# A change to a kernel

A Trainium2 kernel in raw Bass. Each change is traced through the code before it is run; then its result is given, and at the end why.

## The inputs

From the reference program:

~~~python
D_MODEL = 1024
BATCH = 1
SEQ = 256
DEPTH = 4
N_MIXERS = 3
N_SUBLAYERS = 3
N_MOD = 3
Q_BLOCK = 128
LN_EPS = 1e-5
RMS_EPS = 1e-6
DEEPNORM_ALPHA = (2.0 * DEPTH) ** 0.25
DEEPNORM_BETA = (8.0 * DEPTH) ** -0.25
FFN_HIDDEN = ((8 * D_MODEL // 3 + 255) // 256) * 256
FFN_RES_WEIGHT = 0.5
MLA_HEADS = D_MODEL // 128
MLA_Q_RANK = 3 * D_MODEL // 8
MLA_KV_RANK = D_MODEL // 4
MLA_NOPE_DIM = 128
MLA_ROPE_DIM = 64
MLA_V_DIM = 128
ROPE_THETA = 10000.0
DIFF_HEAD_DIM = 64
DIFF_HEADS = D_MODEL // (2 * DIFF_HEAD_DIM)
LAMBDA_STD = 0.1
SSM_INNER = 2 * D_MODEL
SSM_HEAD_DIM = 64
SSM_HEADS = SSM_INNER // SSM_HEAD_DIM
SSM_STATE = 128
SSM_GROUPS = 4
SSM_CONV = 4
SSM_CHUNK = 128
SSM_CONV_DIM = SSM_INNER + 2 * SSM_GROUPS * SSM_STATE
N_MLA_LAYERS = (DEPTH + 2) // 3
N_DIFF_LAYERS = (DEPTH + 1) // 3
N_SSM_LAYERS = DEPTH // 3
DEPTH_2 = 1
N_MEM = 256
GN_EPS = 1e-5
ATT_HEADS = 8
ATT_HEAD_DIM = 64
ATT_WIDTH = ATT_HEADS * ATT_HEAD_DIM
ROT_DIM = ATT_HEAD_DIM // 4
def setup_inputs(seed=0):
    out = dict(first_inputs(seed))
    for name, value in second_inputs(seed + 1).items():
        if name != "x":
            out[name + "_2"] = value
    return out
def setup_inputs(seed=0):
    import zlib
    import numpy as np
    out = dict(_drawn_inputs(seed))
    spreads = {}
    factors = {'mla_q_norm_g': 8.0,
     'mla_kv_norm_g': 8.0,
     'diff_lambda_q': 8.0,
     'diff_lambda_k': 8.0,
     'diff_subln_g': 8.0,
     'ssm_conv_b': 8.0,
     'ssm_d_skip': 8.0,
     'ssm_norm_g': 8.0,
     'ret_gn_g_2': 2.854}
    for name, (base, spread) in spreads.items():
        noise = np.random.default_rng([zlib.crc32(name.encode()), seed]).standard_normal(out[name].shape)
        drawn = base * np.exp(spread * noise) if base else spread * noise
        out[name] = __import__('jax').numpy.asarray(drawn.astype(out[name].dtype))
    for name, factor in factors.items():
        out[name] = (out[name] * factor).astype(out[name].dtype)
    return out
~~~

## The kernel

This version passes the check below. Parts that the changes do not touch are left out, as marked.

~~~python
import math
from contextlib import ExitStack
import numpy as np
import concourse.bass as bass
from concourse import mybir
F32 = mybir.dt.float32
F32R = mybir.dt.float32r
I32 = mybir.dt.int32
ACT = mybir.ActivationFunctionType
ALU = mybir.AluOpType
AX = mybir.AxisListType.X
ds = bass.ds
P = 128
D = 1024
DC = D // P
S = 256
ST = S // P
DEPTH = 4
SUB = 3
# ... lines 20 to 29 left out
MODU = 3 * D // 2
TWO_PI = 2 * math.pi
MLA_H, MLA_ROPE, QR, KVR = 8, 64, 384, 256
# ... lines 33 to 35 left out
def constants():
# ... lines 37 to 66 left out
    def tables(width, rot, theta):
        half = rot // 2
# ... lines 69 to 95 left out
        at, o = {}, 0
# ... lines 97 to 108 left out
def column(name, at=0):
# ... lines 110 to 136 left out
        self.kind, self.args = kind, args
        self.n = n
        self.lin = {}
# ... lines 140 to 142 left out
class Plan:
    def __init__(self, steps):
        self.steps, self.total = [], {}
        self.mods = SUB * DEPTH
# ... lines 147 to 150 left out
        self.lin = 0
# ... lines 152 to 174 left out
    def linear(self, st, name, loads, units=(1, 2), pairs=1):
# ... lines 176 to 180 left out
        st.lin[name] = g
# ... lines 182 to 207 left out
    def plan_xatt(self, st, w):
        self.cols(st, "q", w["q"], 0, D)
        self.cols(st, "k", w["kv"], 0, D)
        self.cols(st, "v", w["kv"], D, 2 * D)
# ... lines 212 to 215 left out
    def plan_mla(self, st, s, w):
        self.linear(st, "latent", [[("cols", w["in"], 0)], [("cols", w["in"], 256)],
                                   [("part", w["in"], 512, 0, 192), ("part", w["in"], 640, 192, 64)]])
        self.linear(st, "q", [[("q_up", w["q"], h, k) for k in range(3)] + [("q_up_rope", w["q"], h, k) for k in range(3)]
                              for h in range(0, MLA_H, 2)], (1, 1))
        self.linear(st, "kv", [[("rows2", w["kv"], h)] for h in range(0, MLA_H, 4)], (2, 2), pairs=2)
        self.project(st, w["out"], DC)
SEMS = sorted({k for v in SIGNALS.values() for k in v})
def walk(eng, g, turn, first=2, last=0):
    rounds = (g.n - first - last) // 4
    if rounds < 2:
        first, rounds = g.n, 0
    elif not last:
        first = g.n - 4 * rounds
    for i in range(first):
        turn(i, None)
    if rounds:
        with eng.Fori(0, rounds) as it:
            for i in range(first, first + 4):
                turn(i, it)
        for i in range(first + 4 * rounds, g.n):
            turn(i, None)
def program(nc, plan, A, out, first, second):
    steps = plan.steps
    NB = len(plan.blocks)
    ctx = ExitStack()
    with ctx:
        def sem(name):
            return ctx.enter_context(nc.semaphore(name))
# ... lines 245 to 247 left out
        def at(name, shape, offset, dt=F32):
            assert base <= offset and offset + 4 * int(np.prod(shape[1:])) <= base + 4 * 53200 - 64
            return nc.alloc_sbuf_tensor_at(name, shape, dt, offset=offset)
        def room(nbytes):
            o = top[0]
            top[0] += (nbytes + 31) // 32 * 32
            return o
        raw = [at(f"raw{i}", [P, SLOT], room(4 * SLOT)) for i in range(RAW)]
        whi = [at(f"whi{i}", [P, SLOT], room(4 * SLOT), F32R) for i in range(2)]
        wlo = [at(f"wlo{i}", [P, SLOT], room(4 * SLOT), F32R) for i in range(2)]
        o_ah, o_al, o_hh, o_hl = room(4 * FC * S), room(4 * FC * S), room(4 * DC * S), room(4 * DC * S)
        A_hi, A_lo = at("A_hi", [P, FC, S], o_ah, F32R), at("A_lo", [P, FC, S], o_al, F32R)
        H_hi, H_lo = at("H_hi", [P, DC, S], o_hh, F32R), at("H_lo", [P, DC, S], o_hl, F32R)
        ax = at("ax", [P, DC, S], room(4 * DC * S))
        o_z = room(4 * DC * S)
        z = at("z", [P, DC, S], o_z)
        o_hf = room(4 * DC * S)
        hf = at("hf", [P, DC, S], o_hf)
        o_s1 = room(4 * 16 * S)
        o_mod = room(4 * 2 * MODU)
        mod_w = at("mod_w", [P, 2, MODU], o_mod)
        crow = at("crow", [DC, P], room(4 * P))
        mod_first = [mod_w[:, 0, :], mod_w[:, 1, :]]
        mod_first += [at(f"mod_first{i}", [P, MODU], o)[:, :] for i, o in enumerate(
            (o_hh, o_hh + 4 * MODU, o_s1, o_s1 + 4 * MODU, o_ah + 4 * ST * D, o_ah + 4 * ST * D + 4 * MODU))]
        mod_acc = at("mod_acc", [P, 2, MODU], room(4 * 2 * MODU))
        K1 = at("K1", [P, first[2]], room(4 * first[2]))
        V = at("V", [P, VCOLS], room(4 * VCOLS))
        cond = at("cond", [P, DC], room(32))
        modc = at("modc", [P, 24], room(96))
        G1, B1, G2, B2, gw = (at(k, [P, DC], room(32)) for k in ("G1", "B1", "G2", "B2", "gw"))
        t8 = at("t8", [P, 2, DC], room(64))
        std = at("std", [P, 2, S], room(8 * S))
# ... lines 281 to 287 stand in the diff
        rows = at("rows", [P, 8, P], o_al)
        x_in = at("x_in", [P, ST, D], o_ah)
        x_out = at("x_out", [P, ST, D], o_s1)
        posi = at("posi", [P, S], o_al + 8192, I32)
# ... lines 292 to 302 left out
        stat = at("stat", [P, 4, 16], room(256))
# ... lines 304 to 318 left out
        dtb, alog = at("dtb", [P, SSM_H], room(128)), at("alog", [P, SSM_H], room(128))
        skiprow, dskip = at("skiprow", [P, SSM_H], room(128)), at("dskip", [P, 16], room(64))
# ... lines 321 to 323 left out
        assert 4 * second[2] + 4 * ST * D <= 8 * 2 * MODU
        assert top[0] <= base + 4 * 53200 - 64, top[0]
        ps = ctx.enter_context(nc.psum_tensor("ps", [P, 8, 512], F32))
        def kc(name, lo=0, hi=None):
            o, w = first[1][name]
            return K1[:, o + lo:o + (w if hi is None else hi)]
        def kc2(name, lo=0, hi=None):
            o, w = second[1][name]
            return K2[:, o + lo:o + (w if hi is None else hi)]
# ... lines 333 to 346 left out
        w_loaded = [sem(f"w_loaded{i}") for i in range(RAW)]
        w_hi, w_lo = sem("w_hi"), sem("w_lo")
        products = sem("products")
        banks_free = [sem("banks_free0"), sem("banks_free1")]
# ... lines 351 to 358 stand in the diff
            x = A[name]
            while len(x.shape) > 1:
                x = x.rearrange("a b -> (a b)") if len(x.shape) == 2 else x.rearrange("a b c -> a (b c)")
            return x.rearrange("(r p) -> r p", p=P)
        def init_loads():
# ... lines 364 to 371 left out
            for i in range(DEPTH):
# ... lines 373 to 383 left out
        def _(sp):
# ... lines 385 to 410 left out
            def load(b, it=None):
                if b >= RAW:
                    sp.wait_ge(w_lo, 2 * (b - RAW + 1) if it is None else 2 * (b - RAW + 1) + 8 * it)
                for kind, *a in plan.blocks[b]:
                    if kind == "cols":
                        w, c = a
                        a = [w, ds(c if it is None else it * 512 + c, 256)]
                    elif kind == "out":
                        w, j = a
                        a = [w, ds(2 * j if it is None else it * 8 + 2 * j, 2)]
                    sp.dma_start(*view(kind, b % RAW, *a)).then_inc(w_loaded[b % RAW], 16)
            def load_mod(sub, k, half, it=None):
                u = 16 * sub + 2 * k + half
                if u >= 2:
                    sp.wait_ge(mod_used, u - 1 if it is None else u - 1 + 2 * it)
                w = A["w_mod"][sub // SUB][:, sub % SUB * 3 * D + half * MODU:][:, 0:MODU]
                row = k * P if it is None else it * P + k * P
                sp.dma_start(mod_w[:, half, :], w[ds(row, P), :]).then_inc(mod_loaded[half], 16)
            for st in steps:
                if st.kind == "init":
# ... lines 431 to 433 left out
                    for u in range(2 * DC):
# ... lines 435 to 440 left out
                        if u >= ring:
                            sp.wait_ge(mod_used, u - ring + 1)
                        w = A["w_mod"][0][u // 2 * P:u // 2 * P + P, u % 2 * MODU:u % 2 * MODU + MODU]
                        sp.dma_start(mod_first[u % ring], w).then_inc(first_loaded[u % ring], 16)
                if st.kind == "ffn":
                    nxt = st.args[0] + 1
                    mods = nxt < min(SUB * DEPTH, plan.mods)
                    def turn_in(i, it):
                        if g.b + i >= 2:
                            load(g.b + i, it)
                        if mods and i >= 2 and i % 2:
                            load_mod(nxt, (i - 2) // 4, (i - 2) // 2 % 2, it)
                    g = st.lin["in"]
                    peeled = 6 if g.b < RAW else 2
                    walk(sp, g, turn_in, peeled)
                    def turn_out(i, it):
                        load(g.b + i, it)
                        if mods and i in (1, 3):
                            load_mod(nxt, 6, i // 2, it)
                    for half in range(2 * mods):
                        load_mod(nxt, 5, half)
                    g = st.lin["out"]
                    walk(sp, g, turn_out, 1, 2)
                    if st.args[0] == SUB * DEPTH - 1:
                        sp.wait_ge(s["mod_sum"], st.n["mod_sum"])
                        sp.dma_start(K2[:, :], second[0]).then_inc(second_loaded, 16)
                        sp.dma_start(mem[:, :, :], A["mem_2"][0].rearrange("(t p) d -> p t d", p=P)).then_inc(second_loaded, 16)
                if st.kind in ("mla", "diff", "ssm", "hyb", "xatt"):
                    nxt = st.args[0] + 1 if st.kind not in ("hyb", "xatt") else 10 ** 6
                    todo = [(nxt, k, half) for k in range(DC) for half in range(2)] if nxt < plan.mods else []
# ... lines 471 to 478 stand in the diff
                if st.kind == "store":
                    sp.wait_ge(s["out_ready"], st.n["out_ready"] + 1)
                    sp.dma_start(out[0].rearrange("(t p) d -> p t d", p=P), x_out[:, :, :]).then_inc(stored, 16)
                    sp.wait_ge(stored, 16)
        @block.gpsimd
# ... lines 484 to 507 stand in the diff
            def link(ins):
                step[0] += 1
                ins.then_inc(act_step, 1)
                act.wait_ge(act_step, step[0])
            def copy(dst, src):
                return nc.scalar.activation(dst, src, ACT.Copy)
            def convert(b, it=None, upb=0):
                if b >= NB:
                    return
                act.wait_ge(w_loaded[b % RAW], plan.load_at[b] if it is None else plan.load_at[b] + 16 * it)
                for h in range(2):
                    if b >= 2:
                        u = plan.used[b - 2][h]
                        act.wait_ge(products, u if it is None else 4 * upb * it + u)
                    copy(whi[b % 2][:, h * HALF:(h + 1) * HALF], raw[b % RAW][:, h * HALF:(h + 1) * HALF]).then_inc(w_hi, 1)
# ... lines 523 to 532 left out
            def attend(n, heads, scale, kind):
                maps = 2 if kind == "diff" else 1
                full = kind == "xatt"
                width = 512 if full else CW
                tiles = ((0, S), (S, 2 * S)) if full else ((0, P), (P, CW))
                def exps(h):
                    act.wait_ge(s["maxed"], n["maxed"] + h + 1)
                    for m in range(maps):
                        for t, (a, b) in enumerate(tiles):
                            src = ps[:, 4 + h % 2, a:b] if full else prob[:, h % 4, m * width + a:m * width + b]
                            i = nc.scalar.activation(prob[:, h % 4, m * width + a:m * width + b], src, ACT.Exp,
                                                     bias=stat[:, h % 4, 4 + 2 * m + t:5 + 2 * m + t], scale=scale,
                                                     accum_out=None if kind == "dilated" else stat[:, h % 4, 8 + 2 * m + t:9 + 2 * m + t])
                    i.then_inc(s["exped"], 1)
                def turned(h):
                    act.wait_ge(s["turned"], n["turned"] + h + 1)
                    if h >= 2:
                        act.wait_ge(s["mixed"], n["mixed"] + h - 1)
                    copy(probT[:, h % 2, 0:width], ps[:, turned_bank(h), 0:width]).then_inc(s["turned_out"], 1)
                def rounded(h):
                    act.wait_ge(s["mixed"], n["mixed"] + h + 1)
                    if kind == "xatt":
                        copy(H_hi[:, 2 * h:2 * h + 2, :], ps[:, mixed_bank(h), :].rearrange("p (c n) -> p c n", c=2)).then_inc(s["mixed_hi"], 1)
                    else:
                        copy(H_hi[:, h, :], ps[:, mixed_bank(h), 0:S]).then_inc(s["mixed_hi"], 1)
                for i in range(heads + 4):
                    if i < heads:
                        exps(i)
                    if 2 <= i < heads + 2:
                        turned(i - 2)
                    if i >= 4 and kind in ("mla", "xatt"):
                        rounded(i - 4)
            def act_init(st, n):
                act.wait_ge(s["c_turned"], 1)
                nc.scalar.activation(cond[:, :], ps[:, 3, 0:DC], ACT.Silu).then_inc(s["cond_ready"], 1)
# ... lines 568 to 579 left out
                nc.scalar.activation(cosm[:, :], ang[:, 1, :], ACT.Sin, bias=kc("misc", 3, 4), scale=-1.0).then_inc(s["rope_sin"], 1)
# ... lines 581 to 583 left out
            def act_ln(st, n):
# ... lines 585 to 590 left out
                nc.scalar.activation(std[:, 0, :], ps[:, 5, 0:S], ACT.Sqrt, bias=kc("misc", 1, 2), scale=1.0 / D).then_inc(s["std"], 1)
# ... lines 592 to 598 left out
            def act_ffn(st, n):
                g = st.lin["in"]
                def gate(i, it=None):
                    p = g.p + i
                    u = g.l + 2 * (i + 1)
                    act.wait_ge(products, u if it is None else 8 * it + u)
                    nc.scalar.activation(sg[:, i // 2 % 2], ps[:, bank(p):bank(p) + 2, 0:S], ACT.Silu)\
                        .then_inc(banks_free[p % 2], 1)
                def product_hi(j, it=None):
                    p = g.p + 2 * j + 1
                    v = plan.free_val[p]
                    act.wait_ge(banks_free[p % 2], v if it is None else 2 * it + v)
# ... lines 611 to 621 left out
            def projected(st):
                g = st.lin["out"]
                walk(act, g, lambda i, it: None if it is None and i == g.n - 1 else convert(g.b + i + 2, it, 2), 1, 2)
            def finish(g):
                convert(g.b + g.n + 1)
            def act_mla(st, n):
                g = st.lin["latent"]
                for j in range(3):
                    convert(g.b + j + 2)
                    evacuate(g, j, lat[:, 2 * j:2 * j + 2, :])
                    act.wait_ge(banks_free[(g.p + j) % 2], plan.free_val[g.p + j])
# ... lines 633 to 665 left out
            def fin_stats(n, i, scale, eps):
                act.wait_ge(s["fin_sum"], n["fin_sum"] + i + 1)
                nc.scalar.activation(z[:, 2 * i:2 * i + 2, :], ps[:, 4 + i, :].rearrange("p (c n) -> p c n", c=2), ACT.Sqrt,
                                     bias=kc("misc", eps, eps + 1), scale=scale).then_inc(s["fin_std"], 1)
# ... lines 670 to 685 left out
            def act_ssm(st, n):
                linear_evac(st.lin["z"], lambda j: Z[:, 2 * j:2 * j + 2, :], ACT.Silu)
                g = st.lin["xbc"]
                for j in range(g.n):
                    p = g.p + j
                    convert(g.b + j + 2)
                    act.wait_ge(banks_free[p % 2], plan.free_val[p])
# ... lines 693 to 722 left out
            def act_hyb(st, n):
# ... lines 724 to 729 left out
                attend(n, 8, 64.0 ** -0.5, "dilated")
# ... lines 731 to 739 left out
                projected(st)
            def act_mem(st, n):
# ... lines 742 to 745 left out
                nc.scalar.activation(tiny[:, 10:12], tiny[:, 8:10], ACT.Sqrt, bias=kc("misc", 2, 3), scale=1.0 / D).then_inc(s["mem_std"], 1)
            def act_xatt(st, n):
# ... lines 748 to 754 left out
                attend(n, XH, 256.0 ** -0.5, "xatt")
                projected(st)
            def act_pre(st, n):
# ... lines 758 to 763 left out
                nc.scalar.activation(std[:, 0, :], ps[:, 5, 0:S], ACT.Sqrt, bias=kc("misc", 2, 3), scale=1.0 / D).then_inc(s["std"], 1)
                split_h(n)
            def act_post(st, n):
# ... lines 767 to 775 left out
                nc.scalar.activation(std[:, 0, :], ps[:, 5, 0:S], ACT.Sqrt, bias=kc("misc", 2, 3), scale=1.0 / D).then_inc(s["std"], 1)
# ... lines 777 to 779 left out
            for st in steps:
                {"init": act_init, "ln": act_ln, "ln_last": act_ln, "ffn": act_ffn, "mla": act_mla, "diff": act_diff, "ssm": act_ssm,
# ... lines 782 to 784 left out
        def _(dve):
            step = [0]
            def link(ins):
                step[0] += 1
                ins.then_inc(dve_step, 1)
                dve.wait_ge(dve_step, step[0])
            tt, ts, stt = nc.vector.tensor_tensor, nc.vector.tensor_scalar, nc.vector.scalar_tensor_tensor
            def convert(b, it=None):
                if b >= NB:
                    return
                for h in range(2):
                    v = 2 * b + h + 1
# ... lines 797 to 802 stand in the diff
                    i, j = divmod(sub, SUB)
                    link(tt(modc[:, 0:16], ps[:, 6, 0:16], vcol(72 * i + 24 * j, 16), ALU.add))
                    link(ts(t8[:, 0, :], modc[:, 8:16], 1.0, None, ALU.add))
                    if sub:
                        g, b = vcol(LNG + 8 * (sub - 1), 8), vcol(LNB + 8 * (sub - 1), 8)
                        tt(G1[:, :], t8[:, 0, :], g, ALU.mult)
                        link(tt(t8[:, 1, :], t8[:, 0, :], b, ALU.mult))
                        tt(B1[:, :], t8[:, 1, :], modc[:, 0:8], ALU.add)
# ... lines 811 to 817 left out
                else:
                    nc.vector.tensor_copy(G2[:, :], vcol(LNG + 8 * (sub - 1), 8))
                    link(nc.vector.tensor_copy(B2[:, :], vcol(LNB + 8 * (sub - 1), 8)))
            def fold(n, ready):
                f = acc[:, 1:3, :]
                for q in range(1, 4):
                    dve.wait_ge(s[ready], n[ready] + q + 1)
                    link(tt(f, f if q > 1 else sq[:, 0:2, :], sq[:, 2 * q:2 * q + 2, :], ALU.add))
                tt(acc[:, 1, :], acc[:, 1, :], acc[:, 2, :], ALU.add).then_inc(s["folded"], 1)
            def gates(sub, n):
                dve.wait_ge(s["mod_sum"], n["mod_sum"] + 2)
                i, j = divmod(sub, SUB)
                link(tt(modc[:, 16:24], ps[:, 7, 0:8], vcol(72 * i + 24 * j + 16, 8), ALU.add))
                ts(gw[:, :], modc[:, 16:24], 1.0 if j == 1 else 0.5, None, ALU.mult)
            def residual():
                for c in range(DC):
                    i = ts(ax[:, c, :], z[:, c, :], G2[:, c:c + 1], B2[:, c:c + 1], ALU.mult, ALU.add)
                i.then_inc(s["ax_ready"], 1)
            def spread(n):
                for c in range(DC):
                    i = ts(hf[:, c, :], z[:, c, :], G1[:, c:c + 1], B1[:, c:c + 1], ALU.mult, ALU.add)
# ... lines 839 to 845 left out
            def dve_init(st, n):
                def modulation(u):
                    k, half = u // 2, u % 2
# ... lines 849 to 851 left out
                    if k == 0:
                        ts(mod_acc[:, half, :], w, cond[:, 0:1], None, ALU.mult).then_inc(mod_used, 1)
                        return
                    dve.wait_ge(mod_used, u - 1)
                    stt(mod_acc[:, half, :], w, cond[:, k:k + 1], mod_acc[:, half, :], ALU.mult, ALU.add).then_inc(mod_used, 1)
                dve.wait_ge(s["cond_ready"], 1)
# ... lines 858 to 863 left out
                link(ts(ang[:, 1, :], ang[:, 0, :], 1.0 / TWO_PI, magic, ALU.mult, ALU.add))
                link(ts(ang[:, 1, :], ang[:, 1, :], magic, None, ALU.subtract))
                c1, c2 = 6.28125, 0.0019350051879882812
                for c in (c1, c2, TWO_PI - c1 - c2):
                    link(stt(ang[:, 0, :], ang[:, 1, :], -c, ang[:, 0, :], ALU.mult, ALU.add))
# ... lines 869 to 874 left out
                nc.vector.tensor_reduce(tiny[:, 4:6], lamrow[:, 0:2, :], AX, ALU.add).then_inc(s["lam_sum"], 1)
# ... lines 876 to 882 left out
                convert(0)
                convert(1)
# ... lines 885 to 890 left out
            def dve_ln(st, n):
                sub = st.args[0]
                def running(c):
# ... lines 894 to 896 left out
                    tt(acc[:, 0, :], acc[:, 0, :] if c > 1 else z[:, 0, :], z[:, c, :], ALU.add).then_inc(s["zsum"], 1)
                g = steps[steps.index(st) - 1].lin["out"]
                for c in range(DC):
# ... lines 900 to 902 left out
                    stt(z[:, c, :], ybank(g, c), gw[:, c:c + 1], ax[:, c, :], ALU.mult, ALU.add).then_inc(s["z_ready"], 1)
# ... lines 904 to 909 left out
                for q in range(4):
                    r = slice(2 * q, 2 * q + 2)
                    stt(z[:, r, :], mean, -1.0 / D, z[:, r, :], ALU.mult, ALU.add).then_inc(s["centred"], 1)
                fold(n, "squared")
                if st.kind == "ln":
                    convert(g.b + g.n)
                coefficients(sub + 1, n)
# ... lines 917 to 920 left out
                if st.kind == "ln":
                    for q, lo in ((0, False), (1, False), (0, True), (2, False), (1, True), (3, False), (2, True), (3, True)):
                        if not lo:
                            for c in (2 * q, 2 * q + 1):
                                i = stt(hf[:, c, :], z[:, c, :], G1[:, c:c + 1], std[:, 1, :], ALU.mult, ALU.mult)
                            i.then_inc(s["hf"], 1)
                        else:
                            dve.wait_ge(s["h_hi"], n["h_hi"] + q + 1)
                            for c in (2 * q, 2 * q + 1):
                                i = stt(H_lo[:, c, :], hf[:, c, :], B1[:, c:c + 1], H_hi[:, c, :].bitcast(F32), ALU.add, ALU.subtract)
                            i.then_inc(s["h_lo"], 1)
                    convert(g.b + g.n + 1)
# ... lines 933 to 936 left out
                if st.kind == "ln":
                    gates(sub + 1, n)
                residual()
            def dve_ffn(st, n):
                g = st.lin["in"]
                def product(j, it=None):
                    p = g.p + 2 * j + 1
                    v = plan.free_val[p - 1]
                    dve.wait_ge(banks_free[(p - 1) % 2], v if it is None else 2 * it + v)
                    u = g.l + 4 * (j + 1)
                    dve.wait_ge(products, u if it is None else 8 * it + u)
                    tt(am[:, j % 2], sg[:, j % 2], ps[:, bank(p):bank(p) + 2, 0:S], ALU.mult).then_inc(banks_free[p % 2], 1)
                def product_lo(j, it=None):
                    v = n["a_hi"] + j + 1
                    dve.wait_ge(s["a_hi"], v if it is None else 2 * it + v)
                    r = slice(2 * j, 2 * j + 2) if it is None else ds(it * 4 + 2 * j, 2)
                    tt(A_lo[:, r, :], am[:, j % 2], A_hi[:, r, :].bitcast(F32), ALU.subtract).then_inc(s["a_lo"], 1)
                def turn(i, it=None):
                    convert(g.b + i + 2, it)
                    if i % 2 == 1:
# ... lines 957 to 969 stand in the diff
                tiles = ((0, S), (S, 2 * S)) if full else ((0, P), (P, CW))
                dve.wait_ge(s["ax_ready"], n["ax_ready"])
                def maxima(h):
                    b = h % 4
# ... lines 974 to 978 left out
                    else:
                        for m in range(maps):
                            src = ps[:, score_bank(h, m, maps), 0:CW]
                            mask = kc("causal") if kind != "dilated" else kc2("dil_add")
                            link(tt(prob[:, b, m * CW:(m + 1) * CW], src, mask, ALU.add))
# ... lines 984 to 987 left out
                    ts(stat[:, b, 4:4 + 2 * maps], stat[:, b, 0:2 * maps], -scale, None, ALU.mult).then_inc(s["maxed"], 1)
                def normal(h):
                    b = h % 4
                    dve.wait_ge(s["exped"], n["exped"] + h + 1)
                    if kind == "dilated":
                        for t, (x, y) in enumerate(tiles):
                            i = stt(prob[:, b, x:y], prob[:, b, x:y], 1.0, kc2("dil_times", x, y), ALU.mult, ALU.mult,
# ... lines 995 to 997 left out
                    if kind == "diff":
# ... lines 999 to 1001 left out
                    if kind == "diff":
                        link(i)
                        for t, (x, y) in enumerate(tiles):
                            i = stt(prob[:, b, x:y], prob[:, b, CW + x:CW + y], stat[:, b, 14 + t:15 + t], prob[:, b, x:y],
                                    ALU.mult, ALU.add)
                    i.then_inc(s["probs"], 1)
                def output(h):
                    if kind in ("mla", "xatt"):
# ... lines 1010 to 1018 left out
                    if kind == "diff":
# ... lines 1020 to 1023 left out
                for i in range(heads + 4):
                    if i < heads:
                        maxima(i)
                    if 1 <= i <= heads:
# ... lines 1028 to 1035 stand in the diff
                for c in range(5):
                    g = vcol(column("mla_q_norm_g", 3 * idx + c)) if c < 3 else vcol(column("mla_kv_norm_g", 2 * idx + c - 3))
                    i = stt(latn[:, c, :], lat[:, c, :], g, std[:, c // 3, :], ALU.mult, ALU.mult)
                    if c in (2, 4):
                        i.then_inc(s["lat_n"], 1)
                for i, (a, b) in enumerate(((0, 3), (3, 5))):
                    dve.wait_ge(s["lat_hi"], n["lat_hi"] + i + 1)
                    tt(A_lo[:, a:b, :], latn[:, a:b, :], A_hi[:, a:b, :].bitcast(F32), ALU.subtract).then_inc(s["lat_lo"], 1)
                dve.wait_ge(s["kr_rot"], n["kr_rot"] + 1)
# ... lines 1045 to 1052 stand in the diff
                for i in range(2):
                    dve.wait_ge(s["qr_rot"], n["qr_rot"] + i + 1)
                    if i:
                        dve.wait_ge(s["qr_ready"], n["qr_ready"] + i)
# ... lines 1057 to 1075 stand in the diff
                    r = slice(2 * i, 2 * i + 2)
                    link(nc.vector.reciprocal(z[:, r, :], z[:, r, :]))
                    stt(O1[:, r, :], O1[:, r, :], tiny[:, 1:2], z[:, r, :], ALU.mult, ALU.mult).then_inc(s["fin_n"], 1)
                    if i:
                        fin_low(n, i - 1)
# ... lines 1081 to 1087 stand in the diff
                    p = g.p + j
                    dve.wait_ge(products, g.l + (j + 1) * g.upb)
                    if j >= 2:
                        dve.wait_ge(s["conv_out"], n["conv_out"] + j - 1)
                    for d in range(4):
                        for c in range(2):
                            src, dst = ps[:, bank(p) + c, 0:S - d], conv[:, j % 2, c, d:S]
                            w = vcol(CONVW + 24 * (3 - d) + 2 * j + c)
                            if d == 0:
                                i = ts(dst, src, w, vcol(column("ssm_conv_b", 2 * j + c)), ALU.mult, ALU.add)
                            else:
                                i = stt(dst, src, w, dst, ALU.mult, ALU.add)
                            if d == 3 and c == 1:
                                i.then_inc(banks_free[p % 2], 1)
                            else:
                                step[0] += 1
                                i.then_inc(dve_step, 1)
                                if d or c:
                                    dve.wait_ge(dve_step, step[0] - 1)
                g = st.lin["dt"]
                convert(g.b + 2)
                dve.wait_ge(products, g.l + 1)
                dve.wait_ge(s["conv_out"], n["conv_out"] + 12)
                link(tt(dts[:, 0], ps[:, bank(g.p):bank(g.p) + 2, 0:SSM_H], dtb[:, :].unsqueeze(1).to_broadcast([P, 2, SSM_H]), ALU.add))
# ... lines 1112 to 1114 left out
                dve.wait_ge(banks_free[g.p % 2], plan.free_val[g.p])
                link(tt(dts[:, 5], dts[:, 4], dts[:, 3], ALU.add))
                stt(dts[:, 6], dts[:, 5], -1.0, alog[:, :].unsqueeze(1).to_broadcast([P, 2, SSM_H]), ALU.mult, ALU.mult).then_inc(s["adt"], 1)
# ... lines 1118 to 1130 left out
                def mixing(h):
# ... lines 1132 to 1134 left out
                    for t, (a, b) in enumerate(((0, S), (S, CW))):
                        i = stt(mixw[:, h % 2, a:b], dec[:, h % 2, a:b], dts[:, 5, t, h:h + 1], CB[:, h // 8, a:b], ALU.mult, ALU.mult)
                    i.then_inc(s["mixing"], 1)
                def output(c):
# ... lines 1139 to 1141 left out
                    link(stt(yt[:, c % 2, :], XC[:, c, :], dskip[:, c:c + 1], ps[:, 6 + c % 2, 0:S], ALU.mult, ALU.add))
# ... lines 1143 to 1150 left out
                for i in range(4):
                    dve.wait_ge(s["fin_std"], n["fin_std"] + i + 1)
                    link(nc.vector.reciprocal(std[:, i % 2, :], std[:, i % 2, :]))
                    for c in range(4 * i, 4 * i + 4):
                        k = stt(Z[:, c, :], Z[:, c, :], vcol(column("ssm_norm_g", c)), std[:, i % 2, :], ALU.mult, ALU.mult)
                    k.then_inc(s["fin_n"], 1)
# ... lines 1157 to 1163 stand in the diff
                dve.wait_ge(second_loaded, 32)
                for i in range(8):
                    X = (QN, KN)[i // 2 % 2]
                    r = slice(4 * (i // 4) + 2 * (i % 2), 4 * (i // 4) + 2 * (i % 2) + 2)
# ... lines 1168 to 1174 left out
                    tt(X[:, r, :], rtmp[:, 0], rtmp[:, 1], ALU.add).then_inc(s["rot_out"], 1)
                attend(n, 8, 64.0 ** -0.5, "dilated")
# ... lines 1177 to 1186 left out
                for i in range(2):
                    dve.wait_ge(s["fin_mean"], n["fin_mean"] + i + 1)
                    r = slice(4 + 2 * i, 6 + 2 * i)
                    stt(O1[:, r, :], ps[:, 4 + i, :].rearrange("p (c n) -> p c n", c=2), -1.0 / P, O1[:, r, :], ALU.mult, ALU.add)\
                        .then_inc(s["fin_cent"], 1)
                dve.wait_ge(s["fin_cent"], n["fin_cent"] + 2)
                for i in range(4):
                    dve.wait_ge(s["fin_std"], n["fin_std"] + i + 1)
                    link(nc.vector.reciprocal(z[:, 2 * i:2 * i + 2, :], z[:, 2 * i:2 * i + 2, :]))
                    for c in range(2 * i, 2 * i + 2):
                        gain = vcol(column("attn_gn_g_2", c)) if i < 2 else vcol(column("ret_gn_g_2", c - 4))
                        k = stt(O1[:, c, :], O1[:, c, :], gain, z[:, c, :], ALU.mult, ALU.mult)
# ... lines 1199 to 1206 left out
                projected(st)
# ... lines 1208 to 1214 left out
            def dve_xatt(st, n):
                for i in range(st.lin["q"].n):
                    convert(st.lin["q"].b + i + 2)
# ... lines 1218 to 1224 left out
                splits(st.lin["k"])
                splits(st.lin["v"])
                attend(n, XH, 256.0 ** -0.5, "xatt")
                projected(st)
            def dve_pre(st, n):
                g = steps[steps.index(st) - 2].lin["out"]
                fold(n, "squared")
                convert(g.b + g.n)
# ... lines 1233 to 1244 left out
            def dve_post(st, n):
# ... lines 1246 to 1249 left out
                for q in range(4):
# ... lines 1251 to 1254 left out
                    tt(ax[:, r, :], ax[:, r, :], z[:, r, :], ALU.add).then_inc(s["ax_ready"], 1)
# ... lines 1256 to 1262 left out
        def _(pe):
# ... lines 1264 to 1271 left out
            def wait_banks(p, it=None):
                if plan.free_need[p] or it is not None:
                    v = plan.free_need[p]
                    pe.wait_ge(banks_free[p % 2], v if it is None else 2 * it + v)
            def wait_split(b, h, it=None):
                v = 2 * b + h + 1
                pe.wait_ge(w_lo, v if it is None else 8 * it + v)
# ... lines 1279 to 1294 left out
            def project(st, x_hi, x_lo, ready, count, per):
                g = st.lin["out"]
                def turn(i, it=None):
# ... lines 1298 to 1306 left out
                    for h, c in order:
                        k = 2 * i + h
                        if c == 0:
                            if h == 0 or per == 1:
                                v = count + k // per + 1
                                pe.wait_ge(ready, v if it is None else 4 * it + v)
# ... lines 1313 to 1329 left out
            def pe_init(st, n):
# ... lines 1331 to 1343 left out
                pe.wait_ge(mod_used, 16)
# ... lines 1345 to 1350 left out
            def pe_ln(st, n):
                more = st.args[0] + 1 < min(plan.mods, SUB * DEPTH)
                if more:
                    pe.wait_ge(mod_used, 16 * (st.args[0] + 2))
# ... lines 1355 to 1362 left out
            def pe_ffn(st, n):
                g = st.lin["in"]
                walk(pe, g, lambda i, it: columns(g, i, H_hi, H_lo, it, wait=(s["h_lo"], n["h_lo"] - 4) if i == 0 else None))
                project(st, A_hi, A_lo, s["a_lo"], n["a_lo"], 2)
            def attend(n, heads, kind):
# ... lines 1368 to 1420 left out
                pe.wait_ge(s["mixed_out"], n["mixed_out"] + heads - 1)
            def pe_mla(st, n):
# ... lines 1423 to 1463 left out
                for i in range(4):
                    p = st.lin["q"].p + i
                    pe.wait_ge(banks_free[p % 2], plan.free_val[p])
# ... lines 1467 to 1471 left out
                for i in range(4):
                    p = g.p + i
                    pe.wait_ge(banks_free[p % 2], plan.free_val[p])
                attend(n, MLA_H, "mla")
                project(st, H_hi, H_lo, s["mixed_out"], n["mixed_out"], 1)
            def read(g, pairs=1):
                for p in range(g.p, g.p + pairs * g.n)[-2:]:
                    pe.wait_ge(banks_free[p % 2], plan.free_val[p])
# ... lines 1480 to 1487 left out
            def pe_diff(st, n):
                row(st.lin["qk"], H_hi, H_lo, wait=(s["h_lo"], n["h_lo"] - 4))
# ... lines 1490 to 1638 left out
def schedule(A):
    def ffn(s):
        return ("ffn", s, A["ffn_w_in"][s // SUB, s % SUB // 2], A["ffn_w_out"][s // SUB, s % SUB // 2])
    todo = [("init",)]
# ... lines 1643 to 1658 left out
def kernel(**inputs):
# ... lines 1660 to 1663 left out
    for name in _INS:
        a = np.ascontiguousarray(inputs[name])
        arrays[f"in_{name}_dram"] = a
        A[name] = nc.dram_tensor(f"in_{name}_dram", a.shape, mybir.dt.from_np(a.dtype), kind="ExternalInput").ap()
    out = nc.dram_tensor("out_0_dram", (1, S, D), F32, kind="ExternalOutput").ap()
    (first, at1), (second, at2) = constants()
    plan = Plan(schedule(A))
    program(nc, plan, A, out, (nc.inline_tensor(first, name="constants_first").ap(), at1, first.shape[1]),
            (nc.inline_tensor(second, name="constants_second").ap(), at2, second.shape[1]))
    r = _run(nc, [arrays], core_ids=[0])
    return r.results[0]["out_0_dram"]
~~~

## The check

Each version is built for the chip and then run in the instruction-level simulator with its race detector on. The run must end, and the outputs must be finite and agree with the reference within bounds. A version can fail by a data race, a semaphore race, a deadlock, NaN or inf, wrong values, a read of memory that it has not written, or a refusal by the build. The simulator fills memory that was never written with NaN and refuses most reads of bytes that still belong to an earlier tile. The race detector takes semaphore waits and drains, with what follows from them, as order. Queue order serves between TensorE's matmuls and transposes, except in the row-tile case below; on another engine it does not order a compute instruction's write after an earlier compute instruction's read, whatever the distance. It also counts as data races, when nothing orders them, two engines on one PSUM bank and 32-partition quadrant, reads included; two matmuls from different row tiles of one tiling mode into one bank and quadrant; and two Pool instructions in which different Q7 cores both read or both write the same 16 partitions, the cores being counted from each operand's start partition. A wait on an engine's compute instruction covers its earlier compute instructions. Most reads of SBUF or PSUM bytes last written under another tensor's name are refused, padding included.

## Change 1, to the kernel above

~~~diff
--- before.py
+++ after.py
@@ -281,7 +281,6 @@
         cosm, sinm = at("cosm", [P, S], room(4 * S)), at("sinm", [P, S], room(4 * S))
         tiny = at("tiny", [P, 64], room(256))
         acc = at("acc", [P, 3, S], room(12 * S))
-        pool_tick = at("pool_tick", [P, 16], room(64))
         sq = at("sq", [P, DC, S], o_s1 + 4 * DC * S)
         sg = at("sg", [P, 2, 2, S], o_s1)
         am = at("am", [P, 2, 2, S], o_s1 + 16 * S)
@@ -351,8 +350,8 @@
         init_loaded, mod_loaded = sem("init_loaded"), [sem("mod_loaded0"), sem("mod_loaded1")]
         c_loaded, first_loaded = sem("c_loaded"), [sem(f"first_loaded{i}") for i in range(len(mod_first))]
         second_loaded = sem("second_loaded")
-        mod_used = sem("mod_used")
-        dve_step, act_step, pool_step = sem("dve_step"), sem("act_step"), sem("pool_step")
+        mod_used, mod_clear = sem("mod_used"), sem("mod_clear")
+        dve_step, act_step = sem("dve_step"), sem("act_step")
         stored = sem("stored")
         s = {k: sem(k) for k in SEMS}
         def rows_of(name):
@@ -471,8 +470,9 @@
                     for g in st.lin.values():
                         for b in range(g.b, g.b + g.n):
                             load(b)
-                            late = g is st.lin["out"] and b == g.b + 1
-                            while todo and (late or b < st.lin["out"].b):
+                            late = st.kind != "ssm" and g is st.lin["out"] and b == g.b + 1
+                            early = g is st.lin["z"] or g is st.lin["out"] if st.kind == "ssm" else b < st.lin["out"].b
+                            while todo and (late or early):
                                 load_mod(*todo.pop(0))
                                 if not late:
                                     break
@@ -484,24 +484,10 @@
         def _(pool):
             n = min(plan.mods, SUB * DEPTH)
             if n > 1:
-                pool.wait_ge(s["cond_ready"], 1)
                 with pool.Fori(1, n) as sub:
                     pool.wait_ge(s["mod_sum"], sub * 2)
                     pool.wait_ge(s["ax_ready"], sub)
-                    for k in range(DC):
-                        for half in range(2):
-                            pool.wait_ge(mod_loaded[half], sub * 128 + 16 * (k + 1) - 128)
-                            nc.gpsimd.tensor_tensor(pool_tick[:, 2 * k + half:2 * k + half + 1], cond[:, 0:1], cond[:, 0:1], ALU.add)
-                            w = mod_w[:, half, :]
-                            if k == 0:
-                                nc.gpsimd.tensor_scalar(mod_acc[:, half, :], w, cond[:, 0:1], 1.0, ALU.mult, ALU.mult)\
-                                    .then_inc(mod_used, 1)
-                                continue
-                            nc.gpsimd.tensor_scalar(w, w, cond[:, k:k + 1], 1.0, ALU.mult, ALU.mult).then_inc(pool_step, 1)
-                            pool.wait_ge(pool_step, sub * 14 - 14 + 2 * (k - 1) + half + 1)
-                            pool.wait_ge(mod_used, sub * 16 + 2 * k + half - 1)
-                            nc.gpsimd.tensor_tensor(mod_acc[:, half, :], mod_acc[:, half, :], w, ALU.add)\
-                                .then_inc(mod_used, 1)
+                    nc.gpsimd.memset(mod_acc[:, :, :], 0.0).then_inc(mod_clear, 1)
         @block.scalar
         def _(act):
             step = [0]
@@ -797,6 +783,18 @@
                     dve.wait_ge(w_hi, v if it is None else 8 * it + v)
                     r = slice(h * HALF, (h + 1) * HALF)
                     tt(wlo[b % 2][:, r], raw[b % RAW][:, r], whi[b % 2][:, r].bitcast(F32), ALU.subtract).then_inc(w_lo, 1)
+            def modulate(sub, k, half, it=None):
+                u = 16 * sub + 2 * k + half
+                loaded = 128 * (sub - 1) + 16 * (k + 1)
+                dve.wait_ge(mod_loaded[half], loaded if it is None else loaded + 16 * it)
+                if k == 0:
+                    dve.wait_ge(mod_clear, sub)
+                dve.wait_ge(mod_used, u - 1 if it is None else u - 1 + 2 * it)
+                c = cond[:, k:k + 1] if it is None else cond[:, ds(it + k, 1)]
+                stt(mod_acc[:, half, :], mod_w[:, half, :], c, mod_acc[:, half, :], ALU.mult, ALU.add).then_inc(mod_used, 1)
+            def next_mods(st):
+                nxt = st.args[0] + 1
+                return [(nxt, k, half) for k in range(DC) for half in range(2)] if nxt < min(SUB * DEPTH, plan.mods) else []
             def coefficients(sub, n):
                 if sub < SUB * DEPTH:
                     dve.wait_ge(s["mod_sum"], n["mod_sum"] + 1)
@@ -957,13 +955,30 @@
                         product(i // 2, it)
                     if i % 2 == 0 and i >= 2:
                         product_lo(i // 2 - 1, it)
+                    if mods and i >= 2 and i % 2:
+                        modulate(mods, (i - 2) // 4, (i - 2) // 2 % 2, it)
+                mods = st.args[0] + 1 if st.args[0] + 1 < min(SUB * DEPTH, plan.mods) else 0
                 walk(dve, g, turn)
                 product_lo(FP - 1)
-                projected(st)
-            def projected(st):
+                def turn_out(i, it):
+                    if it is not None or i < g.n - 2:
+                        convert(g.b + i + 2, it)
+                    if mods and i == 0:
+                        modulate(mods, 5, 0)
+                        modulate(mods, 5, 1)
+                    if mods and i in (1, 3):
+                        modulate(mods, 6, i // 2, it)
                 g = st.lin["out"]
-                walk(dve, g, lambda i, it: None if it is None and i >= g.n - 2 else convert(g.b + i + 2, it), 1, 2)
-            def attend(n, heads, scale, kind):
+                walk(dve, g, turn_out, 1, 2)
+            def projected(st, mods=()):
+                g = st.lin["out"]
+                assert g.n <= 8
+                for i in range(g.n):
+                    if i < g.n - 2:
+                        convert(g.b + i + 2)
+                    if mods:
+                        modulate(*mods.pop(0))
+            def attend(n, heads, scale, kind, mods=()):
                 maps = 2 if kind == "diff" else 1
                 full = kind == "xatt"
                 width = 512 if full else CW
@@ -1028,8 +1043,12 @@
                         normal(i - 1)
                     if i >= 4:
                         output(i - 4)
+                    if mods:
+                        modulate(*mods.pop(0))
+                assert not mods
             def dve_mla(st, n):
-                splits(st.lin["latent"])
+                mods = next_mods(st)
+                splits(st.lin["latent"], mods)
                 idx = st.args[0] // 9
                 dve.wait_ge(s["lat_std"], n["lat_std"] + 1)
                 link(nc.vector.reciprocal(std[:, :, :], std[:, :, :]))
@@ -1045,8 +1064,8 @@
                 tt(rtmp[:, 0, 0, :], lat[:, 5, :], cosm[:, :], ALU.mult)
                 link(tt(rtmp[:, 1, 0, :], ps[:, 5, 0:S], sinm[:, :], ALU.mult))
                 tt(KRp[:, :], rtmp[:, 0, 0, :], rtmp[:, 1, 0, :], ALU.add).then_inc(s["kr_ready"], 1)
-                splits(st.lin["q"])
-                splits(st.lin["kv"])
+                splits(st.lin["q"], mods)
+                splits(st.lin["kv"], mods)
                 cos2 = cosm[:, :].unsqueeze(1).to_broadcast([P, 2, S])
                 sin2 = sinm[:, :].unsqueeze(1).to_broadcast([P, 2, S])
                 dve.wait_ge(s["kr_ready"], n["kr_ready"] + 1)
@@ -1057,19 +1076,22 @@
                     tt(rtmp[:, 0], QRp[:, 2 * i:2 * i + 2, :], cos2, ALU.mult)
                     link(tt(rtmp[:, 1], ps[:, 4 + i, :].rearrange("p (c n) -> p c n", c=2), sin2, ALU.mult))
                     tt(QRp[:, 2 * i:2 * i + 2, :], rtmp[:, 0], rtmp[:, 1], ALU.add).then_inc(s["qr_ready"], 1)
-                attend(n, MLA_H, 192.0 ** -0.5, "mla")
+                attend(n, MLA_H, 192.0 ** -0.5, "mla", mods)
                 projected(st)
-            def splits(g):
+            def splits(g, mods=()):
                 for i in range(g.n):
                     convert(g.b + i + 2)
+                    if mods:
+                        modulate(*mods.pop(0))
             def fin_low(n, i):
                 dve.wait_ge(s["fin_hi"], n["fin_hi"] + i + 1)
                 r = slice(2 * i, 2 * i + 2)
                 tt(H_lo[:, r, :], O1[:, r, :], H_hi[:, r, :].bitcast(F32), ALU.subtract).then_inc(s["fin_lo"], 1)
             def dve_diff(st, n):
-                splits(st.lin["qk"])
-                splits(st.lin["v"])
-                attend(n, 8, 64.0 ** -0.5, "diff")
+                mods = next_mods(st)
+                splits(st.lin["qk"], mods)
+                splits(st.lin["v"], mods)
+                attend(n, 8, 64.0 ** -0.5, "diff", mods)
                 dve.wait_ge(s["mixed_out"], n["mixed_out"] + 8)
                 for i in range(4):
                     dve.wait_ge(s["fin_std"], n["fin_std"] + i + 1)
@@ -1081,7 +1103,8 @@
                 fin_low(n, 3)
                 projected(st)
             def dve_ssm(st, n):
-                splits(st.lin["z"])
+                mods = next_mods(st)
+                splits(st.lin["z"], mods)
                 g = st.lin["xbc"]
                 for j in range(g.n):
                     convert(g.b + j + 2)
@@ -1157,7 +1180,7 @@
                     dve.wait_ge(s["fin_hi"], n["fin_hi"] + i + 1)
                     r = slice(4 * i, 4 * i + 4)
                     tt(A_lo[:, r, :], Z[:, r, :], A_hi[:, r, :].bitcast(F32), ALU.subtract).then_inc(s["fin_lo"], 1)
-                projected(st)
+                projected(st, mods)
             def dve_hyb(st, n):
                 for g in list(st.lin.values())[:-1]:
                     splits(g)
~~~

### Trace

1. Hunks in order.
- SBUF: `pool_tick` goes.
- Semaphores: `pool_step` goes and `mod_clear` comes.
- SP, mixers: `early`/`late` move the ssm modulation loads to the blocks of `z` and `out`.
- Pool: the multiply-add loop over `mod_w` becomes one `memset` of `mod_acc`, incrementing `mod_clear`. The waits on `cond_ready` and `mod_loaded` go.
- DVE: `modulate` and `next_mods` are new.
- DVE ffn: `turn` and a new `turn_out` call `modulate`.
- DVE `projected`, `attend` and `splits` take a `mods` list.
- mla, diff and ssm pass that list on.
- SP's ffn branch is not in the diff.

2. Is the memset ordered? Pool waits `mod_sum >= 2*sub` and `ax_ready >= sub`. The first follows PE's products for sub-1, and PE waits `mod_used` before them (16 in `pe_init`, `16 * (st.args[0] + 2)` in `pe_ln`). Earlier writers and readers of `mod_acc` are therefore finished. DVE waits `mod_clear >= sub` at k = 0 for each half, so the write order Pool to DVE holds. The memset is fp32 in SBUF, which Pool may write.

3. Is the DVE chain on `mod_acc` ordered? Item u = 16*sub + 2k + half waits `mod_used >= u - 1`, which means items 0 to u-2 are complete. Item u-2 is the previous k of the same half. SP's `load_mod` for item u also waits `u - 1`, so `mod_w[half]` is free when overwritten. `mod_loaded[half]` rises 16 per load and 128 per sub, so `128*(sub-1) + 16*(k+1)` names that load exactly. `cond` is ready because `dve_init` waits `cond_ready`. No race shows here.

4. `cond[:, ds(it + k, 1)]` is a [P,1] pointer scalar with a register start. The Trainium skill says a [P,1] fp32 operand is legal; about a register start for a pointer scalar it does not say. Columns 0 to 4 in the `in` loop and 6 to 7 in `out` stay within DC = 8.

5. ffn loop shapes. FFN_HIDDEN is ((2730+255)//256)*256 = 2816, so gate and up have 5632 columns and `in` has 22 blocks of 256. `walk` with first = 2 gives 5 rounds of i = 2..5. Within a round, i = 3 gives `(i-2)//4` = 0, half 0, and i = 5 gives k = 0, half 1. So k = 0..4 are handled on absolute turns 3, 5, 7, ..., 19, 21. `out` has 11 blocks: turn 0 peeled, two rounds of i = 1..4, then 9 and 10. Its DVE items are k = 5 on turn 0, and k = 6 and 7 in the rounds. Sixteen items in all, matching SP.

6. Does SP's order feed DVE's order in the middle of `in`? SP turn i issues `load(g.b + i, it)` and then, on odd i, `load_mod`. DVE turn i first does `convert(g.b + i + 2, it)`, then `modulate`. Take turn 9, relative item 3: SP's `load_mod` waits for item 1, which DVE does on turn 5. DVE turn 5 needs block 7, and SP issued that on its turn 7. The same distance holds at each turn up to 21: the load on turn 21 (item 9) waits for item 7, DVE turn 17, which needs block 19. No cycle inside `in`.

7. The seam between `in` and `out` is different. SP runs, after `turn_in`:
`for half in range(2 * mods): load_mod(nxt, 5, half)`
and only then `walk(sp, g, turn_out, 1, 2)`. In sub 0, nxt = 1:
- `load_mod(1, 5, 0)`: u = 26, wait `mod_used >= 25`. Items 16 to 24 must be done; item 24 is k = 4 half 0, DVE turn 19.
- `load_mod(1, 5, 1)`: u = 27, wait `mod_used >= 26`. Item 25 must be done; it is k = 4 half 1, DVE turn 21.

What must DVE pass before turn 21's `modulate`? Turn 20 calls `convert(g.b + 22)`, the first `out` block, and turn 21 calls `convert(g.b + 23)`, the second. That these are `out` blocks follows from `turn_out(0)`, which begins with `convert(g.b + 2)`, so the first two are converted nowhere else.

8. Can that convert proceed without SP? `convert` on DVE does `dve.wait_ge(w_hi, ...)`. `w_hi` comes from ACT's `convert`, which does `act.wait_ge(w_loaded[b % RAW], plan.load_at[b] ...)`. That count needs SP's `load` of the first `out` block, which is `turn_out(0)`. SP cannot issue it while it sits in the wait of `load_mod(1, 5, 1)`. Loads are issued by SP in program order and the wait is on the issuing sequencer, as the Trainium skill's DMA page puts it: any semaphore wait happens on the issuing sequencer before dispatch.

The ring is: SP waits `mod_used >= 26`; DVE must run item 25 on turn 21; DVE is held on turn 20 at `w_hi`; ACT is held at `w_loaded`; SP has not issued that load. Could another engine raise `mod_used`? Pool's increments were deleted, and the only remaining ones are `dve_init`'s 16 and `modulate`. Nothing breaks the ring.

9. Would ring depth help? RAW bounds how far SP may run ahead, but here SP's block comes from `mod_used`, not from `w_lo`. A larger RAW changes nothing. The old Pool loop could take item 25 independently of weight conversion, so that dependency is new.

10. Remaining places. mla has 3 + 4 + 2 split turns plus 12 in `attend`, enough for 16. SP there issues the late items only after `load(out.b + 1)`, so the seam is clear. ssm has 8 `z` blocks and 8 `out` blocks, one item each. Item 8+j waits for item 6+j, from DVE turn j-2, which needs out block j, loaded just before. That closes.

11. Weighing: the buffers and counts agree, and steps 2 and 3 leave no race before the seam. The fault in steps 7 and 8 is certain on every schedule and is met in the first ffn step, sub 0, since mods = 1 there provided `plan.mods` exceeds 1 (it starts at 12). The register-held scalar column is a lesser doubt about the build. The run is expected to stop with SP, ACT and DVE each waiting on the next.

Verdict before the run: it deadlocks (chance of passing: 4 in 100).

### Result

The version deadlocked.

~~~text
DeadlockException: Deadlock detected!
simulate(): machine quiescent with 6 timeline(s) still parked — deadlock:
  Core 0: DVE waits for ACT, ACT waits for SP, SP waits for DVE.
  The program has branches, so an instruction said to be still to come may never run.
  Core 0: DVE is stuck at I-5093 (TensorTensor, kernel.py:785): w_hi (Sem104) is 44 and must be >= 45. ACT I-1982 (Activation, kernel.py:499) adds 1 on each pass of its loop, and ACT is stuck in that loop at I-2014; 435 more instructions would add to it.
  Core 0: ACT is stuck at I-2014 (RegisterAlu, just before kernel.py:499): w_loaded2 (Sem102) is 80 and must be >= 96. SP I-273 (DMACopy, kernel.py:420) would add 16, but comes 1 instruction after I-271, where SP is stuck; 63 more instructions would add to it.
  Core 0: SP is stuck at I-271 (DMACopy, kernel.py:427): mod_used (Sem122) is 25 and must be >= 26. DVE I-5087 (TensorScalarPtr, kernel.py:794) adds 1 on each pass of its loop, and DVE is stuck in that loop at I-5093; 105 more instructions would add to it.
  Core 0: PE is stuck at I-10496 (EventSemaphore, just before kernel.py:1293): banks_free0 (Sem107) is 10 and must be >= 11. ACT I-1988 (Activation, kernel.py:591) adds 1 on each pass of its loop, and ACT is stuck in that loop at I-2014; 66 more instructions would add to it.
  Core 0: PL is stuck at I-1919 (EventSemaphore, just before kernel.py:490): mod_sum (Sem182) is 2 and must be >= 4. PE I-10986 (Matmult, kernel.py:1350) would add 1, but comes 387 instructions after I-10496, where PE is stuck; 21 more instructions would add to it.
~~~

## Trying a fix

Steps 7 and 8 hold: SP's `mod_used` 25 of 26 is `load_mod(1, 5, 1)`, DVE's `w_hi` 44 of 45 is block 22, and ACT's `w_loaded2` 80 of 96 is its load. With DVE's order kept, SP must issue both first `out` blocks before that wait, then stay one block ahead.

~~~diff
--- before.py
+++ after.py
@@ -454,9 +454,13 @@
                     walk(sp, g, turn_in, peeled)
                     def turn_out(i, it):
-                        load(g.b + i, it)
+                        if i == 0:
+                            load(g.b)
+                        if it is not None or i < g.n - 1:
+                            load(g.b + i + 1, it)
+                        if mods and i == 0:
+                            load_mod(nxt, 5, 0)
+                            load_mod(nxt, 5, 1)
                         if mods and i in (1, 3):
                             load_mod(nxt, 6, i // 2, it)
-                    for half in range(2 * mods):
-                        load_mod(nxt, 5, half)
                     g = st.lin["out"]
                     walk(sp, g, turn_out, 1, 2)
~~~

DVE turns 20 and 21 find their `out` blocks issued, and `out` block 2 precedes the k = 6 load that waits for `turn_out(0)`. Later waits close the same way. The loop now loads blocks 2 to 5 and 6 to 9, turn 9 loads block 10, so `w_loaded` counts are kept. Mixer lists balance at 16 items. The left-out ACT order and later steps, hidden so far, are the remaining risk; success is likely. Chance of passing: 87 in 100.

The patched version passed the check.

The run confirms that the new load order ends the hang and passes the check; the patched version was not run on a chip. The patch cures the fault and keeps the modulation on DVE. On SP the two k = 5 loads, which stood ahead of every `out` block, now stand behind two of them, and the k = 6 and k = 7 loads stand behind one more block load than before.

## Why change 1 failed

The rule that decides is in the code's waits, with the Trainium skill's DMA page: a semaphore wait holds the issuing sequencer, and with it every load behind it. Before the change, Pool did the multiply-adds that raised the count SP waits for, and Pool needed no converted weight block, so the same order on SP was safe. A chip would hang too (not run).

The trace in hindsight. The verdict was right, and steps 7 and 8 decided it. They stopped at the first ring. With DVE's order kept, `turn_out` converts `out` block 2 before items 26 and 27, while SP's load for item 28 waits for item 26. Block 2 therefore has to be issued before that load, and the patched version does so. Step 9 did not know RAW, which is left out; 96 is 6 loads of slot 2, which makes it 4, and the step's conclusion stands. Step 11 left the bound of `plan.mods` open; the stuck `load_mod` shows that modulation loads ran. Step 4's register-held `cond` column did not stop the build, and the patched version keeps it.

To carry over. When work moves onto an engine that also consumes a loader's blocks, list for each of the loader's waits on that work, at the seams between loops and inside them, which loads stand behind it. Check that the engine does the work that the wait asks for before it needs any of those loads, directly or through another engine.
